# A change to a kernel

A Trainium2 kernel in raw Bass. Each change is traced through the code before it is run; then its result is given, and at the end why.

## The inputs

From the reference program:

~~~python
D_MODEL = 1024
BATCH = 1
SEQ = 512
DEPTH = 1
EPS = 1e-6
NEG_INF = -1e30
FORCE_SCORE = 1e4
N_BRANCH = 3
GMLP_WIDTH = 1024
GMLP_GROUPS = 4
GMLP_GROUP_DIM = GMLP_WIDTH // GMLP_GROUPS
GMLP_CHUNK = 128
NSA_HEADS = 16
NSA_KV_GROUPS = 4
NSA_HEAD_DIM = 64
NSA_HPG = NSA_HEADS // NSA_KV_GROUPS
NSA_Q_WIDTH = NSA_HEADS * NSA_HEAD_DIM
NSA_KV_WIDTH = NSA_KV_GROUPS * NSA_HEAD_DIM
CMP_BLOCK = 32
CMP_STRIDE = 16
CMP_HIDDEN = 256
SEL_BLOCK = 64
SEL_TOP_N = 16
WINDOW = 512
NSA_Q_CHUNK = 64
RNN_WIDTH = 1024
RNN_HEADS = 16
RNN_HEAD_DIM = RNN_WIDTH // RNN_HEADS
CONV_WIDTH = 4
LRU_C = 8.0
D_FF = -(-8 * D_MODEL // (3 * 256)) * 256
IN_SPLITS = (GMLP_WIDTH, GMLP_WIDTH, NSA_Q_WIDTH, 6 * NSA_KV_WIDTH, N_BRANCH * NSA_HEADS, RNN_WIDTH, RNN_WIDTH, N_BRANCH * D_MODEL)
D_IN = sum(IN_SPLITS)
DEPTH_2 = 2
HEAD_DIM = 64
N_HEADS_A = 8
N_HEADS_B = 8
N_KV_HEADS_B = 2
DILATED_BRANCHES = ((128, 1), (512, 4), (2048, 16))
WINDOW_B = 128
REL_BUCKETS = 32
RWKV_HEAD = 64
def setup_inputs(seed=0):
    out = dict(first_inputs(seed))
    for name, value in second_inputs(seed + 1).items():
        if name != "x":
            out[name + "_2"] = value
    return out
def setup_inputs(seed=0):
    import zlib
    import numpy as np
    out = dict(_drawn_inputs(seed))
    spreads = {}
    factors = {'gmlp_ln_b': 2.707,
     'nsa_pe_k': 8.0,
     'rnn_ba': 4.947,
     'rnn_bx': 3.595,
     'attn_sink_2': 8.0,
     'rk_gn_w_2': 2.744,
     'rk_gn_b_2': 6.57,
     'rk_w1_2': 6.127,
     'rk_w2_2': 5.954}
    for name, (base, spread) in spreads.items():
        noise = np.random.default_rng([zlib.crc32(name.encode()), seed]).standard_normal(out[name].shape)
        drawn = base * np.exp(spread * noise) if base else spread * noise
        out[name] = __import__('jax').numpy.asarray(drawn.astype(out[name].dtype))
    for name, factor in factors.items():
        out[name] = (out[name] * factor).astype(out[name].dtype)
    return out
~~~

## The kernel

This version passes the check below. Parts that the changes do not touch are left out, as marked.

~~~python
import math
import numpy as np
import concourse.bass as bass
from concourse import mybir
F32 = mybir.dt.float32
F32R = mybir.dt.float32r
BF16 = mybir.dt.bfloat16
ALU = mybir.AluOpType
ACT = mybir.ActivationFunctionType
AX = mybir.AxisListType
P = 128
S = 512
# ... lines 13 to 29 left out
CH = 64
NCH = S // CH
# ... lines 32 to 91 left out
    def at(self, *event):
        if self.counting:
            return self.values.get(event)
        return self.values[event]
# ... lines 96 to 98 left out
    def wait_ge(self, mark):
        if mark is None or self.signals.counting:
            return
        sem, value = mark
        if self.met.get(sem.name, 0) < value:
            self.met[sem.name] = value
            self.e.wait_ge(sem, value)
    def up(self, name, *events, by=1):
        s = self.signals
        s.counts[name] = s.counts.get(name, 0) + by
        self.newest = (s.semaphore(name), s.counts[name])
        for event in events:
            s.values[event] = self.newest
        return self.newest[0], by
# ... lines 113 to 122 left out
def memory(nc, I, out):
    g = Core()
    g.I, g.out, g.sig = I, out, Signals(nc)
    g.at = g.sig.at
    base = -(-nc.sbuf_base // 64) * 64
    g.psum = [nc.alloc_psum_tensor(f"bank{i}", [P, 512], F32) for i in range(4)]
    g.psum_pair = nc.alloc_psum_tensor("banks4_5", [P, 1024], F32)[:, :]
    g.psum += [g.psum_pair[:, 0:512], g.psum_pair[:, 512:1024]]
    g.psum += [nc.alloc_psum_tensor(f"bank{i}", [P, 512], F32) for i in range(6, 8)]
    g.bank_of, g.bank_last, g.turn, g.rotating = {}, {}, 0, ROT
    def area(name, at, n, dtype=F32):
# ... lines 134 to 167 left out
    g.vec, at = {}, 0
# ... lines 169 to 282 left out
        at = W0 + layer * 2 * NB * S
# ... lines 284 to 288 left out
    R = Core()
    g.R = R
    a = Shelf("rwkv", W0, 3 * NB * S + 4 * S)
    R.kv = a.take(2 * NB * S).rearrange("p (a b s) -> p a b s", a=2, s=S)
    R.rT = a.take3(NB, S)
    R.kT, R.vT = R.kv[:, 0], R.kv[:, 1]
    R.hT = R.vT
    R.lw, R.la = a.take(S), a.take(S)
    R.tg = a.take3(2, S)
    W3 = W0 + a.size
    R.mixes = [pair(f"mix{j}", W3 + 2 * j * NB * S, NB * S) for j in range(2)]
    a = Shelf("rwkv_in", W3 + 4 * NB * S, 48 + 3 * S)
    R.own = a.take(48)
    R.raw = [a.take(S) for _ in range(3)]
    R.small = pair("mix_small", W3 + 4 * NB * S + a.size, 3 * S)
    R.kept = three(x_area, S)
    R.AR = [g.slots[(PIECE0["w_ro"] + (j + 1) % 3) % RING].rearrange("p (d c a t) -> p d c a t", d=2, a=2, t=CH) for j in range(3)]
    R.BR = [x_area[:, 2048 * j:2048 * (j + 1)].rearrange("p (a u t) -> p a u t", a=2, t=CH) for j in range(2)]
    a = Shelf("scan_a", SLOT0, 3 * UNIT)
    R.LK = a.take(2048).rearrange("p (a u t) -> p a u t", a=2, t=CH)
    R.X = a.take3(2 * NCH, CH)
    lows = [area(f"scan_low{j}", SLOT0 + 3 * UNIT + (SPLIT0["w_ro"] + j) % 3 * UNIT, UNIT) for j in range(3)]
    R.Y, R.XT = three(lows[0], CH), [three(q, CH) for q in lows[1:]]
    a = Shelf("scan_head", W3 + 2 * NB * S, 2 * NB * S)
    R.eye, R.centre = a.take(CH), a.take(CH)
    R.rm = a.take(S)
    R.wd = [a.take3(2, P) for _ in range(2)]
    R.halves = a.take(48)
    R.w0h, R.a0h, R.ka2, R.omka = R.halves[:, 0:16], R.halves[:, 16:32], R.halves[:, 32:40], R.halves[:, 40:48]
    R.kkh = a.take(8)
    R.kk = a.take(S)
    R.sg, R.ta, R.kd = (a.take3(2, S) for _ in range(3))
    R.e1 = a.take(1056)
    ed = [R.e1[:, 522 * d:522 * d + 522] for d in range(2)]
    R.e0 = three(R.e1[:, 0:1044], 522)[:, :, 1:521].rearrange("p d (c t) -> p d c t", t=65)[:, :, :, 0:CH]
    R.e1s = [three(ed[0][:, 2:522], 65)[:, :, 0:CH], three(ed[1][:, 0:520], 65)[:, :, 0:CH]]
    R.wcs = [a.take3(2, NCH) for _ in range(3)]
    R.BB, R.KB = (a.take3(2, S) for _ in range(2))
    a = Shelf("scan_b", W3, 2 * NB * S)
    R.LM = [a.take3(2 * NCH, CH) for _ in range(2)]
    R.G1, R.TBK = [a.take3(2 * NCH, CH) for _ in range(2)], [a.take3(4 * NCH, CH) for _ in range(2)]
    R.TB, R.TK = [q[:, 0:2 * NCH] for q in R.TBK], [q[:, 2 * NCH:4 * NCH] for q in R.TBK]
    a = Shelf("scan_c", W3 + 4 * NB * S, END - W3 - 4 * NB * S)
    R.wg = [a.take3(2, P) for _ in range(2)]
    R.lm = a.take(2 * 6 * CH).rearrange("p (d l a) -> p d l a", d=2, l=6)
    R.mM = a.take(4 * CH).rearrange("p (d a t) -> p d a t", d=2, a=2)
    assert 48 <= a.top - 16 * CH and a.top <= 48 + 3 * S
    R.TV = [a.take3(NCH, CH) for _ in range(2)]
    R.U, R.SA, R.Sb, R.Sw = (a.take3(2, CH) for _ in range(4))
    R.oS, R.sq = a.take3(2, S), a.take(S)
    R.ys = pair("rwkv_y", W0, NB * S)
    heads_at = W3 + 2 * NB * S
    R.apart = {"ro_unit0": pair("ro_unit0", heads_at + 1208 + S, UNIT), "ro_unit2": pair("ro_unit2", W3 + 4 * UNIT, UNIT),
               "ro_unit3": pair("ro_unit3", W3, UNIT)}
    R.sqs = [R.sq, R.KB[:, 1, :]]
    late_rates = area("last_gate", W0 + 3 * NB * S, 2 * S)
    R.gates = {NB - 2: R.kd, NB - 1: three(late_rates, S)}
# ... lines 346 to 353 left out
    R.t = outcome("rwkv_out", ("w_ro",), NB, "mlp1", "w_m110", rwkv_out, rwkv_gains, g.M[1].hs, stage="rwkv_out")
# ... lines 355 to 359 left out
def bank(g, pe, key, i=None):
    if i is None:
        i = g.turn % g.rotating
        g.turn += 1
    if i in g.bank_last:
        pe.wait_ge(g.at("drained", g.bank_last[i]))
    g.bank_last[i] = key
    g.bank_of[key] = i
    return g.psum[i]
def filled(g, lane, key):
    lane.wait_ge(g.at("filled", key))
    return g.psum[g.bank_of[key]]
# ... lines 372 to 393 left out
def act_unit(g, act, s):
# ... lines 395 to 401 left out
    act.e.activation(halves(g, s)[0], raw, ACT.Copy).then_inc(*act.up("act_unit_high", ("high", s)))
# ... lines 403 to 410 left out
def gemm_steps(name, kt, blocks):
    last = GROUP_END[GROUP_OF[name]]
    for nb in blocks:
# ... lines 414 to 420 left out
        yield "block", nb
        yield from late
def token_steps(name, sets):
    last = GROUP_END[GROUP_OF[name]]
    for n in range(sets):
        for k in range(1, NB, 2):
            s = SPLIT0[name] + (n * NB + k) // 2 + 3
            if k == NB - 1:
                for qt in range(QT):
                    yield "block", (n, qt)
# ... lines 431 to 435 left out
        ps = bank(g, pe, key)
# ... lines 437 to 482 left out
def out_steps(name, kt, last):
    for f in range(2 * kt):
# ... lines 485 to 487 left out
        if f == kt - 1 or (f == 2 * kt - 1 and not last):
            for q in range(QT):
                yield "block", (f // kt, q)
def seam_steps(name, kt):
    last = SPLIT0[name] + kt - 1
    apart = {kt - 6: last, kt - 4: last + 1, kt - 2: last + 2} if kt == NB else {kt - 3: last, kt + 1: last + 1, kt + 2: last + 2}
    for f in range(2 * kt - 8):
# ... lines 495 to 499 left out
        if f == kt - 1:
            for q in range(QT):
                yield "block", (0, q)
def half_of(n):
    return slice(n * 512, n * 512 + 512)
# ... lines 505 to 537 left out
def pe_half_block(g, pe, t, nb, half):
    key, s, at = (t.next, nb), SPLIT0[t.next] + nb, 2 * P * half
    ps = g.psum[g.bank_of[key]] if half else bank(g, pe, key)
# ... lines 541 to 594 left out
        ps = bank(g, pe, ("turned", t.nx, q, c))
# ... lines 596 to 678 left out
    ps = filled(g, dve, (t.last, (n, q)))
# ... lines 680 to 774 left out
def high_part(g, act, key, src, part):
    act.e.activation(part[0], src, ACT.Copy).then_inc(*act.up("act_part_high", ("part_high", key)))
# ... lines 777 to 782 left out
def drain_copy(g, lane, key, dst, src, *events, last=True):
    events = events + ((("drained", key),) if last else ())
    if lane.name == "act":
        return lane.e.activation(dst, src, ACT.Copy).then_inc(*lane.up("act_drained", *events))
# ... lines 787 to 801 left out
        ps = bank(g, pe, ("mixed", fb))
# ... lines 803 to 847 left out
def dve_front(g, dve):
# ... lines 849 to 861 left out
    dve.e.tensor_scalar(g.bdm, g.bd, 1.0 / CH, None, ALU.mult).then_inc(*dve.up("dve_consts", ("bdm",)))
# ... lines 863 to 869 left out
    sums = L.row_sums.rearrange("p (q n) -> p n q", n=2)
# ... lines 871 to 893 left out
        ps = filled(g, dve, ("mixed", fb))
# ... lines 895 to 901 left out
    L, I = g.L1, g.I
# ... lines 903 to 921 left out
    ps = bank(g, pe, "gates")
# ... lines 923 to 932 left out
    ps = bank(g, pe, "gates_t")
# ... lines 934 to 951 left out
def act_nsa_in(g, act):
    L = g.L1
    fence(g, act, "front")
    for what, i in gemm_steps("w_q", NB, range(NB)):
        if what == "unit":
            act_unit(g, act, i)
        elif turns(i) == "act":
            act.e.activation(L.qT[:, i, :], filled(g, act, ("w_q", i))[:, :], ACT.Copy, scale=0.125).then_inc(
                *act.up("act_drained", ("drained", ("w_q", i))))
    for dst, src in ((L.maskb, g.tri), (L.identb, g.ident)):
        act.e.activation(dst, src, ACT.Copy).then_inc(*act.up("act_masks", ("nsa_masks",)))
# ... lines 963 to 970 left out
    ps = filled(g, act, "gates_t")
# ... lines 972 to 994 left out
    L, I = g.L1, g.I
# ... lines 996 to 1029 left out
    ps = bank(g, pe, "kc")
# ... lines 1031 to 1041 left out
    ps = bank(g, pe, "vc")
# ... lines 1043 to 1050 left out
        ps = bank(g, pe, ("cmp", qt))
# ... lines 1052 to 1061 left out
        ps = filled(g, act, ("hid", c))
# ... lines 1063 to 1080 left out
def dve_compress(g, dve):
    L, sm = g.L1, g.L1.sm
    ps = filled(g, dve, "kc")
# ... lines 1084 to 1092 left out
        ps = filled(g, dve, ("cmp", qt))
# ... lines 1094 to 1097 left out
    for qt in range(QT):
        pc = L.Pc[:, qt]
        dve.wait_ge(g.at("cmp", qt))
        dve.e.tensor_reduce(sm[:, qt, 0, :], pc, AX.X, ALU.max).then_inc(*dve.up("dve_cmp"))
# ... lines 1102 to 1115 left out
def dve_compress_weights(g, dve, qt):
# ... lines 1117 to 1119 left out
    dve.e.tensor_reduce(sm[:, 1, :], pc, AX.X, ALU.add).then_inc(*dve.up("dve_cmp"))
# ... lines 1121 to 1134 left out
    at = 0
# ... lines 1136 to 1165 left out
def pe_nsa_scores(g, pe, n, i):
# ... lines 1167 to 1173 left out
    for qt, at in score_blocks(i):
        for ps in banks:
            end_of = at + (qt + 1) * P
            pe.e.matmul(ps[:, end_of - P:end_of], L.identb, L.maskb, start=at == 0, stop=False, skip_group_check=True)
    for qt, at in score_blocks(i):
        w = (qt + 1) * P
        if hh >= 2:
            qh, ql = (q[:, hh, qt * P:(qt + 1) * P] for q in L.qs)
            for q, k in ((qh, kh), (qh, kl), (ql, kh)):
                for par, ps in enumerate(banks):
                    rows = slice(64 * par, 64 * par + 64)
                    m = pe.e.matmul(ps[:, at:at + w], q[rows, :], k[rows, 0:w], start=False, stop=q is ql, skip_group_check=True)
            continue
        for par, ps in enumerate(banks):
            rows = slice(64 * par, 64 * par + 64)
# ... lines 1189 to 1193 left out
        ps = bank(g, pe, ("pt", n, i, par))
        for kt, at in weight_blocks(i):
# ... lines 1196 to 1205 left out
    for kt, at in weight_blocks(i):
# ... lines 1207 to 1215 left out
        ps = bank(g, pe, ("cpt", hh, par))
# ... lines 1217 to 1228 left out
def pe_nsa(g, pe):
    for qt in range(QT):
        pe.wait_ge(g.at("drained", ("w_vt", (0, qt))))
    for n, (hh, br) in enumerate(NSA_JOBS):
        o = g.psum[6 + hh % 2]
# ... lines 1234 to 1253 left out
        ps = filled(g, act, ("score", n, i, par))
        act.wait_ge(g.at("maximum", n, par, SCORE_SETS[i][-1]))
        for qt, at in score_blocks(i):
# ... lines 1257 to 1292 left out
def dve_nsa_maxima(g, dve, n, i):
    for par in range(2):
        ps = filled(g, dve, ("score", n, i, par))
        if n >= 3:
            dve.wait_ge(g.at("weights_read", n - 3))
        for qt, at in score_blocks(i):
            dve.e.tensor_reduce(g.L1.nm[:, n % 3, par, qt, 0:1], ps[:, at:at + (qt + 1) * P], AX.X, ALU.max, negate=True).then_inc(
# ... lines 1300 to 1350 left out
def pe_gates(g, pe, nb):
# ... lines 1352 to 1354 left out
    for j, w in enumerate((L.bda, L.bdx)):
        ps = bank(g, pe, ("ri", nb, j))
        for par in range(2):
            half = slice(64 * par, 64 * par + 64)
# ... lines 1359 to 1374 left out
        at = j * NB + nb
# ... lines 1376 to 1389 left out
def act_rglru(g, act):
# ... lines 1391 to 1403 left out
    for what, i in gemm_steps("w_xr", NB, range(NB)):
# ... lines 1405 to 1411 left out
        act.e.activation(L.xs[i % 2][:, 3:S + 3], filled(g, act, ("w_xr", i))[:, :], ACT.Copy).then_inc(
# ... lines 1413 to 1507 left out
    L, I = g.L1, g.I
# ... lines 1509 to 1571 left out
    ps = filled(g, dve, key)
# ... lines 1573 to 1690 left out
    ps = bank(g, pe, "vb")
# ... lines 1692 to 1699 left out
def act_attn_in(g, act):
    A = g.A
    fence(g, act, "ffn")
    for what, i in gemm_steps("w_a2", NB, range(14)):
        if what == "unit":
            act_unit(g, act, i)
        elif turns(i) == "act":
            ps = filled(g, act, ("w_a2", i))
            if i < 8:
                act.e.activation(A.qT[:, i, :], ps[:, :], ACT.Copy, scale=0.125).then_inc(
# ... lines 1710 to 1763 left out
        at = half_of(half)
        ps = filled(g, dve, ("bv", half))
# ... lines 1766 to 1768 left out
    A, I = g.A, g.I
# ... lines 1770 to 1792 left out
def pe_attn_scores(g, pe, n, i):
# ... lines 1794 to 1798 left out
    for qt, at in attn_blocks(n, i):
        a0, a1 = keys(n, qt)
        for par, ps in enumerate(banks):
            rows = slice(64 * par, 64 * par + 64)
# ... lines 1803 to 1807 left out
        ps = bank(g, pe, ("apt", n, i, par))
        for kt, at in attn_blocks(n, i):
# ... lines 1810 to 1818 left out
    for kt, at in attn_blocks(n, i):
# ... lines 1820 to 1893 left out
        for qt, at in attn_blocks(n, i):
# ... lines 1895 to 1923 left out
def dve_attn_weighted(g, dve, n, qt):
    A = g.A
    for par in range(2):
        pb = A.Pb[2 * (n % 3) + par][:, qt, slice(*keys(n, qt))]
# ... lines 1928 to 1960 left out
def pool_attn(g, pool):
    A = g.A
    for n in range(NB):
        pool.wait_ge(g.at("afactors", n))
        for par in range(2):
            pb = A.Pb[2 * (n % 3) + par][:, QT - 1, slice(*keys(n, QT - 1))]
# ... lines 1967 to 2057 left out
    return cols(g.R.mixes[WIDE[c][1]], k) if c in WIDE else cols(g.R.small, k % 3)
def mix_sum(g, c, k):
    return g.R.raw[k % 3] if c in WIDE else g.R.kept[:, k, :]
def pe_side_gemm(g, pe, name, blocks, part, ready, after=None):
    banks = [bank(g, pe, (name, nb)) for nb in blocks]
    for k in range(NB):
        for nb, ps in zip(blocks, banks):
# ... lines 2065 to 2090 left out
def act_mix_own(g, act, c, k):
    R, m = g.R, 8 * c + k
# ... lines 2093 to 2096 left out
        before = (c, k - 3) if k >= 3 else ({2: 0, 3: 2}.get(c), (6, 7, 5)[k])
# ... lines 2098 to 2103 left out
    act.e.activation(mix_sum(g, c, k), R.hT[:, k, :], ACT.Copy, scale=R.own[:, m:m + 1]).then_inc(*act.up("act_mix", ("mix_own", c, k)))
# ... lines 2105 to 2109 left out
        before = (c, k - 3) if k >= 3 else ({4: 1, 5: 4}.get(c), (6, 7, 5)[k])
# ... lines 2111 to 2114 left out
    R, m = g.R, 8 * c + k
# ... lines 2116 to 2139 left out
def act_rwkv_in(g, act, first):
    R = g.R
# ... lines 2142 to 2147 left out
    for c, (name, _) in WIDE.items():
# ... lines 2149 to 2167 left out
        for what, i in gemm_steps(name, NB, range(n)):
# ... lines 2169 to 2172 left out
            dst, f = {1: (R.lw, ACT.Tanh), 4: (R.la, ACT.Copy), 5: (R.tg[:, i, :], ACT.Sigmoid)}[small]
# ... lines 2174 to 2176 left out
    R = g.R
# ... lines 2178 to 2215 left out
def pool_rwkv_in(g, pool, first):
    R, I = g.R, g.I
# ... lines 2218 to 2220 left out
    for dst, src in ((R.eye, I["eyes"][:, 0:CH]), (R.centre, I["eyes"][:, CH:P]), (R.rm, I["starts"][0, :].partition_broadcast(P))):
# ... lines 2222 to 2233 left out
def chunks(ap):
    return ap.rearrange("p (c t) -> p c t", t=CH)
def packed(ap):
    return ap.rearrange("p (a b) -> p a b", b=CH)
def both(ap):
    return ap.unsqueeze(1).broadcast_to((P, 2, S))
def pe_heads(pe, out, left, right, start=True, stop=True, cross=0):
    for h in range(2):
        rows, to = slice(64 * h, 64 * h + 64), slice(64 * (h ^ cross), 64 * (h ^ cross) + 64)
        m = pe.e.matmul(out[to], left[rows], right[rows], start=start, stop=stop, skip_group_check=True)
    return m
def slot(d, c, h):
    return 8 * d + c // 2 * 2 + h
def by_two(ap, j):
    return ap.rearrange("p (n j) t -> p j n t", j=2)[:, j]
def pe_quarter(pe, out, left, right, frm, to, start=True, stop=True):
    rows, into = slice(64 * frm, 64 * frm + 64), slice(64 * to, 64 * to + 64)
    return pe.e.matmul(out[into], left[rows], right[rows], start=start, stop=stop, skip_group_check=True)
def block(ps, n):
    return ps[:, n * CH:(n + 1) * CH]
def pe_to_pairs(g, pe, key, left, right):
    banks = [bank(g, pe, key + (h,)) for h in range(2)]
    for u in range(2 * NCH):
        for h in range(2):
            m = pe_quarter(pe, block(banks[h], u // 2), left[:, u, :], right[:, u, :], h, u % 2)
    m.then_inc(*pe.up("pe_inverse", ("filled", key + (0,)), ("filled", key + (1,))))
def pe_to_heads(g, pe, key, left, right, cross=0):
    banks = [bank(g, pe, key + (j,)) for j in range(2)]
    for u in range(2 * NCH):
        for h in range(2):
            n = slot(u // NCH, u % NCH, h)
            m = pe_quarter(pe, block(banks[u % 2], u // 2), left[:, n, :], right(n), u % 2, h ^ cross)
    m.then_inc(*pe.up("pe_inverse", ("filled", key + (0,)), ("filled", key + (1,))))
def pe_last_turned(g, pe, key, left, right):
    banks = [bank(g, pe, key + (d,)) for d in range(2)]
    for u in range(2 * NCH):
        m = pe_heads(pe, block(banks[u // NCH], u % NCH), left[:, u, :], right[:, u, :], cross=1)
    m.then_inc(*pe.up("pe_inverse", ("filled", key + (0,)), ("filled", key + (1,))))
def pe_turned_pairs(g, pe, key, src):
    banks = [bank(g, pe, key + (j,)) for j in range(2)]
# ... lines 2274 to 2282 stand in the diff
    for b in range(-2, NB - 1):
        running = {k: stage(b + ahead) for k, (stage, ahead) in plan.items() if stage and 0 <= b + ahead < NB}
        for k in ORDER[lane.name]:
            if k in running:
                next(running[k], None)
        for rest in running.values():
            for _ in rest:
                pass
def pe_head(g, pe, b):
    R = g.R
    lw, la = R.lw, R.la
    for event in (("drained", ("w_rw", 0)), ("drained", ("w_ra", 0))):
        pe.wait_ge(g.at(*event))
    ps = bank(g, pe, ("kk2", b))
    pe.wait_ge(g.at("kk_square", b))
    pe.e.matmul(ps[:, :], g.bd, R.kk, start=True, stop=True, skip_group_check=True).then_inc(*pe.up("pe_head", ("filled", ("kk2", b))))
    yield
    pe.wait_ge(g.at("wd", b))
    for d in range(2):
        own, other = slice(64 * d, 64 * d + 64), slice(64 - 64 * d, 128 - 64 * d)
        ps = bank(g, pe, ("decay_in", b, d))
        pe.e.matmul(ps[:, :], R.wd[b % 2][own, 0, :], lw[own], start=True, stop=True, skip_group_check=True).then_inc(
            *pe.up("pe_head", ("filled", ("decay_in", b, d))))
        ps = bank(g, pe, ("rate_in", b, d))
# ... lines 2307 to 2311 left out
def act_head(g, act, b):
    R = g.R
# ... lines 2314 to 2327 left out
    act.e.activation(R.kk, R.kk, ACT.Exp, scale=-0.5).then_inc(*act.up("act_head", ("kk_inverse", b)))
    yield
    for d in range(2):
        at = slice(8 * d + b, 8 * d + b + 1)
# ... lines 2332 to 2343 left out
    act.e.activation(R.kd, R.ta, ACT.Identity, scale=R.ka2[:, b:b + 1], bias=R.omka[:, b:b + 1]).then_inc(*act.up("act_head", ("kd_factor", b)))
# ... lines 2345 to 2355 left out
    for d in range(2):
        last = R.e1s[d][:, :, 0:1] if d else R.e1s[d][:, :, CH - 1:CH]
        act.e.activation(R.wcs[b % 3][:, d, :].unsqueeze(2), last, ACT.Copy).then_inc(*act.up("act_head", ("wc", b)))
    yield
    act.e.activation(R.sg, R.sg, ACT.Exp, scale=DECAY).then_inc(*act.up("act_head", ("e2", b)))
    yield
def dve_head(g, dve, b):
    R = g.R
    kT, rT = R.kT[:, b, :], R.rT[:, b, :]
    ps = filled(g, dve, ("kk2", b))
# ... lines 2366 to 2402 left out
    for d in range(2):
        dve.e.scalar_tensor_tensor(R.AR[b % 3][:, d, :, 0, :], chunks(R.kk), -2.0, R.e0[:, d], ALU.mult, ALU.mult).then_inc(
# ... lines 2405 to 2414 left out
def pool_head(g, pool, b):
    R = g.R
# ... lines 2417 to 2420 left out
    for d in range(2):
        pool.wait_ge(g.at("e1", b, d))
        pool.e.tensor_tensor(R.AR[b % 3][:, d, :, 1, :], chunks(R.rT[:, b, :]), R.e1s[d], ALU.mult).then_inc(
            *pool.up("pool_head", ("rho", b)))
        yield
def pe_rows(g, pe, b):
    R = g.R
    for d in range(2):
# ... lines 2429 to 2431 left out
        for src, ps in zip((R.BB, R.KB), banks):
            for n in range(NCH // 2):
# ... lines 2434 to 2438 left out
    for c in range(NCH):
        for h in range(2):
            m = pe_quarter(pe, block(banks[h], c // 2), R.vT[:, b, c * CH:(c + 1) * CH], R.centre, h, c % 2)
# ... lines 2442 to 2444 left out
        ps = bank(g, pe, ("bonus", b, e))
# ... lines 2446 to 2449 left out
def act_rows(g, act, b):
    R, o = g.R, b % 2
# ... lines 2452 to 2458 left out
    for h in range(2):
        key = ("tv", b, h)
        drain_copy(g, act, key, by_two(R.TV[o], h), packed(filled(g, act, key)[:, 0:256]), key)
    yield
def dve_rows(g, dve, b):
    R = g.R
    for e in range(2):
        ps = filled(g, dve, ("bonus", b, e))
# ... lines 2467 to 2470 left out
        dve.e.tensor_tensor(dst, R.vT[:, b, :], ps[:, :], ALU.mult).then_inc(
            *dve.up("dve_middle", ("bonus", b), ("drained", ("bonus", b, e))))
        yield
def pe_middle(g, pe, b):
    R, o = g.R, b % 2
    AR, XT = R.AR[b % 3], R.XT[o]
    for d in range(2):
        pe.wait_ge(g.at("bb", b))
        pe.wait_ge(g.at("kb", b))
        pe.wait_ge(g.at("minus_kk", b))
        pe.wait_ge(g.at("rho", b))
        for q in range(2):
            banks = [bank(g, pe, ("products", b, d, q, h)) for h in range(2)]
            for e, src in enumerate((R.BB, R.KB)):
                for c in range(4 * q, 4 * q + 4):
                    right = AR[:, d, c].rearrange("p a t -> p (a t)")
                    at = (2 * e + c // 2 % 2) * P
                    for h in range(2):
                        m = pe_quarter(pe, banks[h][:, at:at + P], src[:, d, c * CH:(c + 1) * CH], right, h, c % 2)
# ... lines 2490 to 2501 stand in the diff
                pe.wait_ge(g.at("masked", b, 1, d))
                pe.wait_ge(g.at("x", b, 0, d))
            else:
                pe.wait_ge(g.at("y", b, 1, d))
            ps = bank(g, pe, (name, b, 1, d))
            for u in range(8 * d, 8 * d + 8):
                m = pe_heads(pe, ps[:, u % 8 * CH:(u % 8 + 1) * CH], left[:, u, :], right[:, u, :])
# ... lines 2509 to 2515 stand in the diff
        yield
# ... lines 2517 to 2528 stand in the diff
            pe_to_pairs(g, pe, ("x", b, level), XT, R.Y)
        else:
            pe_last_turned(g, pe, ("xt", b, level), R.Y, XT)
        yield
def act_middle(g, act, b):
    R, o = g.R, b % 2
    def whole(name, dst, d, level):
        key = (name, b, level, d)
        drain_copy(g, act, key, dst[:, 8 * d:8 * d + 8, :], packed(filled(g, act, key)[:, :]), key)
    def both(key, place):
        for j in range(2):
            k = key + (j,)
            drain_copy(g, act, k, place(j), packed(filled(g, act, k)[:, :]), k)
# ... lines 2542 to 2551 stand in the diff
        yield from both(("xt", b, level), lambda j: R.XT[o][:, 8 * j:8 * j + 8, :])
        if level == 2:
            yield from both(("g1", b), lambda j: by_two(R.G1[o], j))
def dve_middle(g, dve, b):
    R, o = g.R, b % 2
    for d in range(2):
        for q in range(2):
            if b:
                dve.wait_ge(g.at("masked", b - 1, 5, d))
                for j in range(2):
                    dve.wait_ge(g.at("filled", ("g1", b - 1, j)))
            if b >= 2:
                dve.wait_ge(g.at("advanced", b - 2))
            for h in range(2):
                key = ("products", b, d, q, h)
                u = slice(8 * d + 4 * q + h, 8 * d + 4 * q + 4, 2)
                prod = filled(g, dve, key)[:, :].rearrange("p (e n a t) -> p a e n t", e=2, n=2, a=2)
                for a, dst in ((0, R.LK), (1, R.BR[o])):
                    mask = R.mM[:, d, a, :].unsqueeze(1).unsqueeze(1).broadcast_to((P, 2, 2, CH))
                    dve.e.tensor_tensor(dst[:, :, u, :], prod[:, a], mask, ALU.mult).then_inc(
                        *dve.up("dve_middle", ("masked_products", b, d), ("drained", key)))
# ... lines 2573 to 2578 stand in the diff
            *dve.up("dve_middle", ("y", b, 1, d), ("drained", ("y", b, 1, d))))
        yield
    for level in range(2, 6):
        for j in range(2):
            key = ("y", b, level, j)
            dve.e.tensor_tensor(by_two(R.Y, j), packed(filled(g, dve, key)[:, :]), R.eye.unsqueeze(1).broadcast_to((P, NCH, CH)),
                                ALU.add).then_inc(*dve.up("dve_middle", key, ("drained", key)))
            yield
def pool_middle(g, pool, b):
    R, o = g.R, b % 2
    def masked(level, d):
        u = slice(8 * d, 8 * d + 8)
        if level >= 2:
            for j in range(2):
                pool.wait_ge(g.at("filled", ("y", b, level - 2, j)) if level > 2 else g.at("xt", b, 0, d))
        pool.e.tensor_tensor(R.LM[level % 2][:, u, :], R.LK[:, 0, u, :], R.lm[:, d, level, :].unsqueeze(1).broadcast_to((P, NCH, CH)),
                             ALU.mult).then_inc(*pool.up("pool_middle", ("masked", b, level, d)))
    for d in range(2):
        u = slice(8 * d, 8 * d + 8)
        pool.wait_ge(g.at("masked_first", b, d))
        if b:
            for j in range(2):
                pool.wait_ge(g.at("filled", ("y", b - 1, 5, j)))
        masked(0, d)
        yield
        pool.wait_ge(pool.newest)
        if b >= 2:
            pool.wait_ge(g.at("advanced", b - 2))
        pool.e.tensor_tensor(R.XT[o][:, u, :], R.LM[0][:, u, :], R.eye.unsqueeze(1).broadcast_to((P, NCH, CH)), ALU.add).then_inc(
            *pool.up("pool_middle", ("xt", b, 0, d)))
        yield
    for level in range(1, 6):
        for d in range(2):
            masked(level, d)
            yield
def pe_advance(g, pe, b):
# ... lines 2615 to 2621 stand in the diff
        if i:
            pe.wait_ge(g.at("o_added", b, i - 1))
# ... lines 2624 to 2644 stand in the diff
        for d, c, h, n in heads:
            m = pe_quarter(pe, answer[h], XT[:, 8 * d + c, :], R.U[:, d, :] if i else G1[:, 8 * d + c, :], 1 - h, c % 2,
                           start=i == 0, stop=False)
# ... lines 2648 to 2655 stand in the diff
            for d, c, h, n in heads:
                pe_quarter(pe, change[1 - c % 2], TK[:, n, :], TV[:, n % 8, :], c % 2, h, start=False, stop=False)
            for d, c, h, n in heads:
# ... lines 2659 to 2665 stand in the diff
    R, o, wc = g.R, b % 2, g.R.wcs[b % 3]
    steps = g.psum_pair.rearrange("p (k x) -> p k x", k=2)
    before, answer, change = (steps[:, :, j * CH:(j + 1) * CH] for j in range(3))
    dve.wait_ge(g.at("wc", b))
    for i in range(NCH):
        if i:
            dve.wait_ge(g.at("filled", ("as", b, i)))
            dve.e.tensor_tensor(R.U, before, R.G1[o][:, i:2 * NCH - i:2 * NCH - 1 - 2 * i, :], ALU.add).then_inc(
                *dve.up("dve_advance", ("u", b, i)))
            if i < NCH - 1:
                dve.wait_ge(g.at("state", b, i - 1))
                w = wc.rearrange("p d c -> p (d c)")[:, i:2 * NCH - i:2 * NCH - 1 - 2 * i].unsqueeze(2).broadcast_to((P, 2, CH))
                dve.e.tensor_tensor(R.Sw, R.Sb, w, ALU.mult).then_inc(*dve.up("dve_advance", ("carried", b, i)))
        yield
        dve.wait_ge(g.at("filled", ("sa", b, i)))
        dve.e.tensor_copy(R.SA, answer).then_inc(*dve.up("dve_advance", ("sa", b, i)))
        yield
        if i < NCH - 1:
# ... lines 2684 to 2686 left out
            for d in range(2):
                c = (i, NCH - 1 - i)[d]
                new = change[:, 1 - c % 2, :]
                if i:
                    dve.e.scalar_tensor_tensor(R.Sb[:, d, :], new, wc[:, d, c:c + 1], R.Sw[:, d, :], ALU.mult, ALU.add).then_inc(
                        *dve.up("dve_advance", ("state", b, i)))
                else:
                    dve.e.tensor_scalar(R.Sb[:, d, :], new, wc[:, d, c:c + 1], None, ALU.mult).then_inc(
# ... lines 2695 to 2697 left out
    ps = bank(g, pe, ("variance", b, d), i)
# ... lines 2699 to 2702 left out
    ps = bank(g, pe, ("o_gate", b, d), i)
    pe.wait_ge(g.at("wg", b))
    pe.e.matmul(ps[:, :], g.R.wg[b % 2][:, d, :], g.R.tg[:, d, :], start=True, stop=True, skip_group_check=True).then_inc(
        *pe.up("pe_tail", ("filled", ("o_gate", b, d))))
def pe_tail(g, pe, b):
    for d in range(2):
        pe_variance(g, pe, b, d)
        yield
    for d in range(2):
        pe_gate(g, pe, b, d)
    pe.mark("wg_read", b)
    yield
def y_part(g, b):
    return ("w_ro", b), g.R.rT[:, b, :], cols(g.R.ys, b)
def act_tail(g, act, b):
    R = g.R
    act.wait_ge(g.at("advanced", b))
    if b:
# ... lines 2721 to 2727 stand in the diff
            act_ro_unit(g, act, 0)
        act.wait_ge(g.at("o_copied", b))
        if d:
            act.wait_ge(g.at("o_scaled", b, 0))
        elif b:
            act.wait_ge(g.at("o_scaled", b - 1, 1))
        act.e.activation(R.sq, R.oS[:, d, :], ACT.Square).then_inc(*act.up("act_tail", ("o_square", b, d)))
        yield
        act.e.activation(R.sq, filled(g, act, ("variance", b, d))[:, :], ACT.Ln, bias=g.eps[:, 1:2]).then_inc(
            *act.up("act_tail", ("drained", ("variance", b, d))))
        yield
        act.wait_ge(act.newest)
        act.e.activation(R.sq, R.sq, ACT.Exp, scale=-0.5).then_inc(*act.up("act_tail", ("o_root", b, d)))
        yield
def dve_tail(g, dve, b):
    R = g.R
    for d in range(2):
        dve.wait_ge(g.at("o_root", b, d))
        dve.e.tensor_tensor(R.oS[:, d, :], R.oS[:, d, :], R.sq, ALU.mult).then_inc(*dve.up("dve_tail", ("o_scaled", b, d)))
# ... lines 2747 to 2750 left out
    dve.e.scalar_tensor_tensor(R.oS, R.oS, g.vec["gn_w"][:, b:b + 1], R.kv[:, :, b, :], ALU.mult, ALU.add).then_inc(
        *dve.up("dve_tail", ("o_bonus", b)))
    yield
    dve.wait_ge(g.at("o_bonus", b))
    for d in range(2):
        ps = filled(g, dve, ("o_gate", b, d))
        dve.e.scalar_tensor_tensor(R.oS[:, d, :], R.oS[:, d, :], g.vec["gn_b"][:, b:b + 1], ps[:, :], ALU.add, ALU.mult).then_inc(
            *dve.up("dve_tail", ("o_gated", b), ("drained", ("o_gate", b, d))))
        yield
def pool_tail(g, pool, b):
    R = g.R
# ... lines 2762 to 2765 left out
    pool.e.tensor_tensor(R.rT[:, b, :], R.oS[:, 0, :], R.oS[:, 1, :], ALU.add).then_inc(*pool.up("pool_tail", ("o_sum", b)))
# ... lines 2767 to 2769 left out
def pe_scan(g, pe, first):
    fence(g, pe, "rwkv_in")
    g.rotating = SCAN_ROT
    stages(pe, first_head(lambda b: pe_head(g, pe, b), first), lambda b: pe_rows(g, pe, b), lambda b: pe_middle(g, pe, b),
           lambda b: pe_advance(g, pe, b), lambda b: pe_tail(g, pe, b))
# ... lines 2775 to 2777 left out
def act_scan(g, act, first):
    fence(g, act, "rwkv_in")
    stages(act, first_head(lambda b: act_head(g, act, b), first), lambda b: act_rows(g, act, b), lambda b: act_middle(g, act, b),
           None, lambda b: act_tail(g, act, b))
    act_last(g, act)
def dve_scan_set(g, dve):
    R = g.R
# ... lines 2785 to 2790 left out
def dve_scan(g, dve, first):
# ... lines 2792 to 2794 left out
    stages(dve, first_head(lambda b: dve_head(g, dve, b), first), lambda b: dve_rows(g, dve, b), lambda b: dve_middle(g, dve, b),
           lambda b: dve_advance(g, dve, b), lambda b: dve_tail(g, dve, b))
# ... lines 2797 to 2804 left out
def pe_ro(g, pe, n, k, q, first, last):
    R, f = g.R, n * NB + k
    key, s = ("w_ro", (n, q)), SPLIT0["w_ro"] + f // 2
    ps = bank(g, pe, key, 4 * n + q) if k == first else g.psum[4 * n + q]
# ... lines 2809 to 2826 left out
def pe_last(g, pe):
    R, b = g.R, NB - 1
    advance = pe_advance(g, pe, b)
# ... lines 2830 to 2869 left out
    R, b, t = g.R, NB - 1, g.R.t
# ... lines 2871 to 2896 left out
def ro_free(unit):
    b = NB - 1
    turned = ("filled", ("xt", b, 5, 1))
    return {0: (("bb", b), ("kb", b)), 1: (turned, ("advanced", b - 1)), 2: (("advanced", b - 1),), 3: (turned,),
            4: (("unit_read", SPLIT0["w_ro"] + 1),), 5: (("advanced", b),), 6: (turned,), 7: (("unit_read", SPLIT0["w_ro"] + 2),)}[unit]
def act_ro_unit(g, act, unit):
# ... lines 2903 to 2907 left out
    act.e.activation(halves(g, s)[0], raw, ACT.Copy).then_inc(*act.up("act_unit_high", ("high", s)))
def act_gate_copy(g, act, b, d):
    key = ("o_gate", b, d)
    drain_copy(g, act, key, g.R.gates[b][:, d, :], filled(g, act, key)[:, :], ("gate_kept", b, d))
def act_roots_of(g, act, b):
    sqs = g.R.sqs
    for d in range(2):
        act.e.activation(sqs[d], filled(g, act, ("variance", b, d))[:, :], ACT.Ln, bias=g.eps[:, 1:2]).then_inc(
            *act.up("act_tail", ("drained", ("variance", b, d))))
    yield
    for d in range(2):
        act.wait_ge(g.at("drained", ("variance", b, d)))
        act.e.activation(sqs[d], sqs[d], ACT.Exp, scale=-0.5).then_inc(*act.up("act_tail", ("o_root", b, d)))
    yield
def act_last(g, act):
    R, b = g.R, NB - 2
    act.wait_ge(g.at("o_sum", b - 1))
# ... lines 2925 to 2931 stand in the diff
        act.wait_ge(g.at(*event))
    for d in range(2):
        act.e.activation(R.sqs[d], R.oS[:, d, :], ACT.Square).then_inc(*act.up("act_tail", ("o_square", b, d)))
    act.wait_ge(g.at("filled", ("bonus", b + 1, 1)))
    for d in range(2):
        act_gate_copy(g, act, b, d)
    roots = act_roots_of(g, act, b)
    next(roots)
    for d in range(2):
        act_gate_copy(g, act, b + 1, d)
    act_ro_unit(g, act, 2)
    next(roots)
    act_ro_unit(g, act, 3)
    act_ro_unit(g, act, 6)
    act.wait_ge(g.at("o_sum", b))
    high_part(g, act, *y_part(g, b))
    end(g, act, "scan")
# ... lines 2949 to 2956 stand in the diff
    act_ro_unit(g, act, 4)
    next(roots)
    act_ro_unit(g, act, 5)
    act.wait_ge(g.at("o_sum", b))
    high_part(g, act, *y_part(g, b))
    act_ro_unit(g, act, 7)
    act_unit(g, act, SPLIT0["w_m110"])
    act_unit(g, act, SPLIT0["w_m110"] + 1)
    fence(g, act, "scan")
    act_seam(g, act, R.t, [("block", (0, q)) for q in range(QT)])
    end(g, act, "rwkv_out")
def dve_last_scaled(g, dve, b, d):
    R = g.R
    dve.wait_ge(g.at("o_root", b, d))
    dve.e.tensor_tensor(R.oS[:, d, :], R.oS[:, d, :], R.sqs[d], ALU.mult).then_inc(*dve.up("dve_tail", ("o_scaled", b, d)))
def dve_last_bonus(g, dve, b):
    R = g.R
    dve.wait_ge(g.at("o_scaled", b, 1))
    dve.e.scalar_tensor_tensor(R.oS, R.oS, g.vec["gn_w"][:, b:b + 1], R.kv[:, :, b, :], ALU.mult, ALU.add).then_inc(
        *dve.up("dve_tail", ("o_bonus", b)))
def dve_last_gated(g, dve, b, d):
    R = g.R
    dve.wait_ge(g.at("o_bonus", b))
    dve.wait_ge(g.at("gate_kept", b, d))
    dve.e.scalar_tensor_tensor(R.oS[:, d, :], R.oS[:, d, :], g.vec["gn_b"][:, b:b + 1], R.gates[b][:, d, :], ALU.add, ALU.mult).then_inc(
        *dve.up("dve_tail", ("o_gated", b)))
def dve_last_sum(g, dve, b):
    R = g.R
    dve.wait_ge(g.at("o_gated", b))
    dve.e.tensor_tensor(R.rT[:, b, :], R.oS[:, 0, :], R.oS[:, 1, :], ALU.add).then_inc(*dve.up("dve_tail", ("o_sum", b)))
# ... lines 2987 to 3002 left out
    steps(1)
    dve_last_gated(g, dve, b, 0)
    steps(1)
    dve_last_gated(g, dve, b, 1)
    steps(1)
    dve_last_sum(g, dve, b)
    steps(1)
    low_unit(g, dve, s + 3)
    steps(1)
    low_part(g, dve, *y_part(g, b))
    steps(1)
    low_unit(g, dve, s + 6)
    for _ in advance:
        pass
    end(g, dve, "scan")
def dve_rwkv_out(g, dve):
# ... lines 3019 to 3026 stand in the diff
    for d in range(2):
        dve_last_scaled(g, dve, b, d)
    dve_last_bonus(g, dve, b)
    for d in range(2):
        dve_last_gated(g, dve, b, d)
    dve_last_sum(g, dve, b)
    low_part(g, dve, *y_part(g, b))
    low_unit(g, dve, s + 5)
    low_unit(g, dve, s + 7)
    fence(g, dve, "scan")
    for half in range(2):
        dve.wait_ge(g.at("x_back", half))
    dve_seam(g, dve, R.t, [("block", (0, q)) for q in range(QT)] + [("unit", s + NB), ("unit", s + NB + 1)])
    end(g, dve, "rwkv_out")
def pool_x_back(g, pool, half):
    q = slice(2 * half, 2 * half + 2)
# ... lines 3043 to 3050 left out
def pool_rwkv_out(g, pool):
    b = NB - 1
    pool.wait_ge(g.at("landed", PIECE0["w_ro"] + 2))
    for event in (("advanced", b), ("state", b, NCH - 2), ("o_gated", b - 1)):
# ... lines 3055 to 3130 left out
    R = g.R
# ... lines 3132 to 3180 left out
def program(nc, I, out):
# ... lines 3182 to 3187 left out
    with nc.Block() as block:
        block.tensor(lambda e: pe_program(g, Lane("pe", e, g.sig)))
        block.scalar(lambda e: act_program(g, Lane("act", e, g.sig)))
        block.vector(lambda e: dve_program(g, Lane("dve", e, g.sig)))
        block.gpsimd(lambda e: pool_program(g, Lane("pool", e, g.sig)))
        block.sync(lambda e: sp_program(g, Lane("sp", e, g.sig)))
# ... lines 3194 to 3206 left out
def _constants():
    c = {}
    f = np.float32
    c["ident"] = np.eye(P, dtype=f)
    i = np.arange(P)
    c["tri"] = np.where(i[None, :] <= i[:, None], 0.0, NEG).astype(f)
    c["bd"] = np.kron(np.eye(2), np.ones((64, 64))).astype(f)
# ... lines 3214 to 3223 left out
    s, t = np.arange(CH)[:, None], np.arange(CH)[None, :]
    lv = [(s // n + 1 == t // n) & (s // (2 * n) == t // (2 * n)) for n in (1,) + LEVELS]
    lv = [[np.tile(m, (2, 1)) for m in ms] for ms in (lv, [m.T for m in lv])]
    eye = np.eye(CH)
    c["eyes"] = np.tile(np.concatenate([eye, eye - 1.0 / CH], 1), (2, 1)).astype(f)
# ... lines 3229 to 3232 left out
    c["starts"] = (np.arange(S) % CH > 0).astype(f).reshape(1, -1)
    return c
def _layout(x):
# ... lines 3236 to 3264 left out
    for layer in range(2):
        for j in range(2):
            half = slice(j * MLP // 2, (j + 1) * MLP // 2)
# ... lines 3268 to 3294 left out
    I = {n: nc.dram_tensor(f"in_{n}", a.shape, mybir.dt.from_np(a.dtype), kind="ExternalInput").ap()
         for n, a in arrays.items()}
# ... lines 3297 to 3302 left out
~~~

## The check

Each version is built for the chip and then run in the instruction-level simulator with its race detector on. The run must end, and the outputs must be finite and agree with the reference within bounds. A version can fail by a data race, a semaphore race, a deadlock, NaN or inf, wrong values, a read of memory that it has not written, or a refusal by the build. The simulator fills memory that was never written with NaN and refuses most reads of bytes that still belong to an earlier tile. The race detector takes semaphore waits and drains, with what follows from them, as order. Queue order serves between TensorE's matmuls and transposes, except in the row-tile case below; on another engine it does not order a compute instruction's write after an earlier compute instruction's read, whatever the distance. It also counts as data races, when nothing orders them, two engines on one PSUM bank and 32-partition quadrant, reads included; two matmuls from different row tiles of one tiling mode into one bank and quadrant; and two Pool instructions in which different Q7 cores both read or both write the same 16 partitions, the cores being counted from each operand's start partition. A wait on an engine's compute instruction covers its earlier compute instructions. Most reads of SBUF or PSUM bytes last written under another tensor's name are refused, padding included.

## Change 1, to the kernel above

~~~diff
--- before.py
+++ after.py
@@ -2274,9 +2274,9 @@
     for n in range(NCH):
         m = pe.e.transpose(banks[n // 4][:, n % 4 * P:(n % 4 + 1) * P], src[:, 2 * n:2 * n + 2, :].rearrange("p a t -> p (a t)"), g.ident)
     m.then_inc(*pe.up("pe_inverse", ("filled", key + (0,)), ("filled", key + (1,))))
-ORDER = {"pe": "mmmaatmahramarmamratmmamhammahamrtammamamaamamatamaahmmaamaram",
-         "act": "tthtttrrmrrmthrthmmhhtmmhhtmmhmmmrmmmahhhmmhhmmmmmmm",
-         "dve": "ammmmmammamhaatamamaahmmattarrttammhahaharhaammahahahahmmatmhahhaa",
+ORDER = {"pe": "mmmaatmahraaramratmmamhammahamrtammamamaamamatamaahmmaamaram",
+         "act": "tthtttrrrrthrthmmhhtmmhhtmmhmmmrmmmahhhmmhhmmmmmmm",
+         "dve": "ammmmmammamhaatammmamaahmmattarrttammhahaharhaammahahahahmmatmhahhaa",
          "pool": "mmrmmmmmmmrtmmmttmhhmmhah"}
 def stages(lane, head, rows, middle, advance, tail):
     plan = {"a": (advance, 0), "t": (tail, -1), "h": (head, 2), "m": (middle, 1), "r": (rows, 1)}
@@ -2490,12 +2490,7 @@
             m.then_inc(*pe.up("pe_products", ("filled", ("products", b, d, q, 0)), ("filled", ("products", b, d, q, 1))))
             yield
     for d in range(2):
-        ps = bank(g, pe, ("x", b, 0, d))
         pe.wait_ge(g.at("xt", b, 0, d))
-        for c in range(NCH):
-            m = pe_heads(pe, ps[:, c * CH:(c + 1) * CH], XT[:, 8 * d + c, :], R.eye)
-        m.then_inc(*pe.up("pe_inverse", ("filled", ("x", b, 0, d))))
-        yield
     for name, left, right in (("y", R.LM[1], R.X), ("x", XT, R.Y)):
         for d in range(2):
             if name == "y":
@@ -2509,7 +2504,7 @@
             m.then_inc(*pe.up("pe_inverse", ("filled", (name, b, 1, d))))
             yield
     for level in range(2, 6):
-        for j in range(2):
+        for j in (1, 0):
             pe.wait_ge(g.at("masked", b, level, j))
             pe.wait_ge(g.at("x", b, level - 1, j))
         pe_to_heads(g, pe, ("y", b, level), R.LM[level % 2], lambda n: R.X[:, n, :])
@@ -2517,12 +2512,12 @@
         pe_turned_pairs(g, pe, ("xt", b, level - 1), R.X)
         yield
         if level == 3:
-            for j in range(2):
+            for j in (1, 0):
                 pe.wait_ge(g.at("tv", b, j))
                 pe.wait_ge(g.at("masked_products", b, j))
             pe_to_heads(g, pe, ("g1", b), R.LK[:, 1], lambda n: R.TV[o][:, n % 8, :], cross=1)
             yield
-        for j in range(2):
+        for j in (1, 0):
             pe.wait_ge(g.at("y", b, level, j))
             pe.wait_ge(g.at("xt", b, level - 1, j))
         if level < 5:
@@ -2542,10 +2537,9 @@
             yield
     if b >= 2:
         act.wait_ge(g.at("advanced", b - 2))
-    for level in range(2):
-        for d in range(2):
-            whole("x", R.X, d, level)
-            yield
+    for d in range(2):
+        whole("x", R.X, d, 1)
+        yield
     for level in range(1, 6):
         if 1 < level < 5:
             yield from both(("x", b, level), lambda j: by_two(R.X, j))
@@ -2573,6 +2567,11 @@
                     if a == 0:
                         dve.mark("masked_first", b, d)
                 yield
+    for d in range(2):
+        u = slice(8 * d, 8 * d + 8)
+        dve.wait_ge(g.at("xt", b, 0, d))
+        dve.e.transpose(R.X[:, u, :], R.XT[o][:, u, :]).then_inc(*dve.up("dve_middle", ("x", b, 0, d)))
+        yield
     for d in range(2):
         ps = packed(filled(g, dve, ("y", b, 1, d))[:, :])
         dve.e.tensor_tensor(R.Y[:, 8 * d:8 * d + 8, :], ps, R.eye.unsqueeze(1).broadcast_to((P, NCH, CH)), ALU.add).then_inc(
@@ -2615,7 +2614,12 @@
     R, o = g.R, b % 2
     AR, BR, XT, G1, TB, TK, TV = R.AR[b % 3], R.BR[o], R.XT[o], R.G1[o], R.TB[o], R.TK[o], R.TV[o]
     before, answer, change = ([g.psum[4 + k][:, j * CH:(j + 1) * CH] for k in range(2)] for j in range(3))
-    O = [g.psum[6 + d] for d in range(2)]
+    def O(d, c):
+        return g.psum[6 + c // 4][:, (4 * d + c % 4) * CH:(4 * d + c % 4 + 1) * CH]
+    def pe_of_values(c, h):
+        n, frm, to = slot(0, c, h), slice(64 * (c % 2), 64 * (c % 2) + 64), slice(64 * h, 64 * h + 64)
+        out = g.psum[6 + c // 4][to].rearrange("p (d n t) -> p d n t", d=2, n=4)[:, :, c % 4]
+        pe.e.matmul(out, TV[frm, n, :], BR[frm, 1, n::8, :], start=True, stop=False, skip_group_check=True)
     for i in range(NCH):
         at = [(d, (i, NCH - 1 - i)[d]) for d in range(2)]
         heads = [(d, c, h, slot(d, c, h)) for d, c in at for h in range(2)]
@@ -2624,21 +2628,21 @@
             pe.wait_ge(g.at("state", b, i - 1))
             (d, c), (e, f) = at
             pe_heads(pe, before[d], AR[:, d, c, 0, :], R.Sb[:, d, :], stop=False, cross=1)
-            pe_heads(pe, block(O[e], f), R.Sb[:, e, :], AR[:, e, f, 1, :], stop=False)
+            pe_heads(pe, O(e, f), R.Sb[:, e, :], AR[:, e, f, 1, :], start=False, stop=False)
             pe_heads(pe, before[e], AR[:, e, f, 0, :], R.Sb[:, e, :], stop=False, cross=1).then_inc(
                 *pe.up("pe_advance", ("filled", ("as", b, i))))
-            pe_heads(pe, block(O[d], c), R.Sb[:, d, :], AR[:, d, c, 1, :], stop=False).then_inc(*pe.up("pe_advance", ("o_begun", b, i)))
+            pe_heads(pe, O(d, c), R.Sb[:, d, :], AR[:, d, c, 1, :], start=False, stop=False).then_inc(*pe.up("pe_advance", ("o_begun", b, i)))
         elif b:
             pe.wait_ge(g.at("o_copied", b - 1))
         yield
         if i:
             pe.wait_ge(g.at("u", b, i))
         else:
-            for j in range(2):
+            for j in (1, 0):
                 pe.wait_ge(g.at("g1", b, j))
                 pe.wait_ge(g.at("xt", b, 5, j))
                 pe.wait_ge(g.at("tv", b, j))
-            for d in range(2):
+            for d in (1, 0):
                 pe.wait_ge(g.at("tbk", b, d, 0))
                 pe.wait_ge(g.at("tbk", b, d, 1))
                 pe.wait_ge(g.at("masked_products", b, d))
@@ -2648,8 +2652,9 @@
         m.then_inc(*pe.up("pe_advance", ("filled", ("sa", b, i))))
         if i:
             pe.wait_ge(g.at("o_begun", b, i))
-        for d, c, h, n in heads:
-            pe_quarter(pe, block(O[d], c), TV[:, n % 8, :], BR[:, 1, n, :], c % 2, h, start=i == 0, stop=False)
+        for j in ((0, 1), (2,), (3,))[i] if i < 3 else ():
+            for c, h in ((j, 0), (j, 1), (NCH - 1 - j, 0), (NCH - 1 - j, 1)):
+                pe_of_values(c, h)
         yield
         pe.wait_ge(g.at("sa", b, i))
         if i < NCH - 1:
@@ -2659,7 +2664,7 @@
                 m = pe_quarter(pe, change[1 - c % 2], TB[:, n, :], R.SA[:, h, :], c % 2, h, start=False)
             m.then_inc(*pe.up("pe_advance", ("filled", ("ds", b, i))))
         for d, c, h, n in heads:
-            m = pe_quarter(pe, block(O[d], c), R.SA[:, h, :], BR[:, 0, n, :], c % 2, h, start=False)
+            m = pe_quarter(pe, O(d, c), R.SA[:, h, :], BR[:, 0, n, :], c % 2, h, start=False)
         m.then_inc(*pe.up("pe_advance", ("advanced", b), ("o_added", b, i)))
         yield
 def dve_advance(g, dve, b):
@@ -2721,7 +2726,7 @@
         act.wait_ge(g.at("o_sum", b - 1))
         high_part(g, act, *y_part(g, b - 1))
     for d in range(2):
-        act.e.activation(R.oS[:, d, :], g.psum[6 + d][:, :], ACT.Copy).then_inc(*act.up("act_tail", ("o_copied", b)))
+        act.e.activation(R.oS[:, :, d * S // 2:(d + 1) * S // 2], g.psum[6 + d].rearrange("p (d t) -> p d t", d=2), ACT.Copy).then_inc(*act.up("act_tail", ("o_copied", b)))
         yield
     for d in range(2):
         if d and b == NB - 3:
@@ -2925,7 +2930,7 @@
     high_part(g, act, *y_part(g, b - 1))
     act.wait_ge(g.at("advanced", b))
     for d in range(2):
-        act.e.activation(R.oS[:, d, :], g.psum[6 + d][:, :], ACT.Copy).then_inc(*act.up("act_tail", ("o_copied", b)))
+        act.e.activation(R.oS[:, :, d * S // 2:(d + 1) * S // 2], g.psum[6 + d].rearrange("p (d t) -> p d t", d=2), ACT.Copy).then_inc(*act.up("act_tail", ("o_copied", b)))
     act_ro_unit(g, act, 1)
     act.wait_ge(g.at("o_copied", b))
     for event in (("o_scaled", b - 1, 1), ("filled", ("products", b + 1, 1, 1, 1)), ("tokens", b + 1)):
@@ -2949,8 +2954,9 @@
 def act_rwkv_out(g, act):
     R, b = g.R, NB - 1
     act.wait_ge(g.at("advanced", b))
-    act.e.activation(R.oS[:, 0, :], g.psum[6][:, :], ACT.Copy).then_inc(*act.up("act_tail", ("o_copied", b, 0)))
+    act.e.activation(R.oS[:, :, 0:S // 2], g.psum[6].rearrange("p (d t) -> p d t", d=2), ACT.Copy).then_inc(*act.up("act_tail", ("o_copied", b, 0)))
     act.wait_ge(act.newest)
+    act.wait_ge(g.at("o_copied", b, 1))
     act.e.activation(R.sqs[0], R.oS[:, 0, :], ACT.Square).then_inc(*act.up("act_tail", ("o_square", b, 0)))
     roots = act_roots_of(g, act, b)
     next(roots)
@@ -3019,8 +3025,9 @@
     R, b, s = g.R, NB - 1, SPLIT0["w_ro"]
     dve.wait_ge(g.at("advanced", b))
     dve.wait_ge(g.at("o_sum", b - 1))
-    dve.e.tensor_copy(R.oS[:, 1, :], g.psum[7][:, :]).then_inc(*dve.up("dve_tail", ("o_copied", b, 1)))
+    dve.e.tensor_copy(R.oS[:, :, S // 2:S], g.psum[7].rearrange("p (d t) -> p d t", d=2)).then_inc(*dve.up("dve_tail", ("o_copied", b, 1)))
     dve.wait_ge(dve.newest)
+    dve.wait_ge(g.at("o_copied", b, 0))
     dve.wait_ge(g.at("o_scaled", b - 1, 1))
     dve.e.tensor_tensor(R.sqs[1], R.oS[:, 1, :], R.oS[:, 1, :], ALU.mult).then_inc(*dve.up("dve_tail", ("o_square", b, 1)))
     low_unit(g, dve, s + 4)
~~~

### Trace

1. Hunks, in order.
- `ORDER`: two `m` fewer for pe and act, two more for dve.
- `pe_middle`: the `("x", b, 0, d)` products (a rotating bank each) go. Only the wait on `("xt", b, 0, d)` stays.
- `pe_middle` levels: wait loops reversed.
- `act_middle`: only level 1 of `x` is copied by `whole`.
- `dve_middle`: `dve.e.transpose` writes `R.X[:, u, :]` from `R.XT[o]` and raises `("x", b, 0, d)`.
- `pe_advance`: `O(d, c)` now lies in bank `6 + c // 4`, columns `(4d + c%4)*64`. `pe_of_values` is new, with `start=True`. The state products get `start=False`. Value products are issued for j=0,1 at i=0, j=2 at i=1, j=3 at i=2.
- `act_tail`, `act_last`, `act_rwkv_out`, `dve_rwkv_out`: banks 6 and 7 are copied into half of the columns of both directions of `R.oS`. Two cross waits on `o_copied` are added.

2. `ORDER`: PE drops two yields in the `("x", b, 0, d)` loop and its string loses two `m`. ACT drops two `whole` yields and loses two. DVE gains two yields and `haatamam` becomes `haatmmmamam`. The first DVE `m` slots are four product masks, then two transposes that wait on Pool's `xt`, which needs `masked_first`, marked during the masks. Nothing there waits on a later DVE step. The interleaving with the other stages is not walked in full. No cycle is visible.

3. Does a Vector transpose give the 64x64 transpose that `R.X` needs? The Trainium skill's VectorE page says it handles 32x32 blocks only. `XT` at that moment is `LM[0] + eye`. Level 0 of `lv` keeps `s + 1 == t` with `s // 2 == t // 2`, so entries sit inside 2x2 cells. Off-diagonal 32x32 blocks are zero and each diagonal block stays where it is, for both halves of the partitions. The block transpose equals the full one. The operands are SBUF fp32 on matching partitions. The value question closes.

4. Who still reads `R.X` when DVE overwrites it for b? PE's `pe_turned_pairs(("xt", b-1, 4), R.X)` comes after the level 5 `y` of b-1, so Pool's wait on `("filled", ("y", b-1, 5, j))` does not cover it. DVE, however, has run `filled(g, dve, ("products", b, d, q, h))`. Those PE products are issued after all of the middle of b-1, and a wait on an engine's compute instruction covers its earlier compute instructions. ACT's old writes of `R.X` were waited for by PE through `("x", b-1, 4, j)` before `y` 5. The new reader, PE's `y` level 1, keeps its waits on `x` b 0 d and `masked` b 1 d. Closed.

5. ACT later overwrites `XT[o]` and `X`. ACT's `x` 1 copies wait for PE's filled `x` 1, behind PE's `y` 1, which waited for both transposes. Safe. Reversed wait loops request the same marks; the order of waiting changes nothing in what is covered by the end.

6. `O` addressing: d=0, c=0 is bank 6 columns 0:64; d=1, c=0 is bank 6 columns 256:320; d=0, c=7 is bank 7 columns 192:256; d=1, c=7 is bank 7 columns 448:512. `pe_of_values(c, h)` outputs two runs of 64 columns for d=0,1: 128 columns. Its moving side, `BR[frm, 1, n::8, :]` with n = `slot(0, c, h)` = `c // 2 * 2 + h`, takes slots n and n+8, which are the two directions of `slot`. `TV[frm, n]` has n below 8. Shapes fit, and the output stays inside one bank.

7. Row tiles at i=0. The loop takes j=0: (c,h) = (0,0), (0,1), (7,0), (7,1). Then j=1: (1,0), (1,1), (6,0), (6,1). Rows `frm` are `64 * (c % 2)`:
- (0,0): rows 0-63, bank 6, output partitions 0-63.
- (0,1): rows 0-63, bank 6, partitions 64-127.
- (7,h): rows 64-127, bank 7.
- (1,0): rows 64-127, bank 6, partitions 0-63.
- (6,0): rows 0-63, bank 7, partitions 0-63.
Is anything between (0,0) and (1,0)? `pe_of_values` has no `then_inc` and the loop has no wait. Both are 64x64 tiles of one mode, in different row tiles, writing bank 6 quadrants 0 and 1. The same holds for (7,0) and (6,0) in bank 7. The Trainium skill's PSUM page says that two TensorE writes from different row tiles of one tiling mode into one bank and quadrant collide, and that software must order them; queue order does not serve.

8. Did the earlier code have the same pair? At i=0 it wrote `block(O[0], 0)` from rows 0-63 and `block(O[1], 7)` from rows 64-127, in banks 6 and 7: one row tile per bank. From i=1 the state products (row tile h to h) were separated from the values by `o_begun`, and from the previous step by `o_added`. So the old layout kept row tiles apart where no wait stood; the new one does not.

9. Middle trip, i=1: after `o_begun`, values c=2 (rows 0-63, bank 6) and c=5 (rows 64-127, bank 7). Then `pe.wait_ge(g.at("sa", b, 1))`, which rests on `filled ("sa", b, 1)`, raised before the values. Next `O(0, 1)` gets the SA product from rows 64-127 in bank 6. Nothing orders it after c=2's write: a second cross-tile pair. At i=2, c=3 (rows 64-127) against the SA product of c=2 (rows 0-63) repeats it. At i=7 no values are issued and the waits `o_added`, `o_begun` separate the rest.

10. Written bits. `start=True` for c=1 clears bits over all of bank 6 in its quadrants, columns 0:64 included. The later `pe_quarter(pe, O(d, c), R.SA..., start=False)` for c=0 then finds clear bits and overwrites the value sum. At i=1 the start of c=2 does the same to c=1. The values would also be wrong, even with the row tiles ordered.

11. Copies: `R.oS[:, :, 0:256]` from bank 6 viewed (d, 256) matches the layout. In `act_rwkv_out` and `dve_rwkv_out` each lane issues its copy before waiting for the other's mark, so no circular wait appears.

12. Weighing: the pair (0,0) against (1,0) in step 7 occurs in the first `pe_advance` on every schedule and has no order at all, so the race detector is expected to meet it. The lost partial sums of step 10 would show only at the final comparison. The forecast is a data race on PSUM bank 6.

Verdict before the run: it fails with a data race (chance of passing: 4 in 100).

### Result

The version failed with a data race.

~~~text
PsumBankConflict: PSUM bank conflict (core 0): PE WRITE(bank6) and the earlier PE WRITE(bank6) both use PSUM bank 6, partitions 0-31, and nothing orders them: the earlier instruction is PE instruction #9445 and engine PE is only synchronized with PE instructions through #9408. PSUM collision: two Tensor Engine matmuls from different row tiles (stationary operands at SBUF partitions 0 and 64, tiling mode 64x64) write the same PSUM bank quadrant (partitions 0-63 and 0-63) without ordering. The PE array runs different row tiles of one tiling mode concurrently; on trn2 this is NRT error 1004 (PSUM_COLLISION) at 4 or more fp32 columns per matmul and silently wrong sums at 1-2 columns.
Prior Instruction I-11259 :  PE Matmult out=[dt.float32@bank6_set:[[512, 64], [256, 2], [1, 64]]] in=[dt.float32@x_51_set+1024:[[4096, 64], [512, 2], [1, 64]], dt.float32@scan_c_124_set+1536:[[5280, 64], [1, 64]]] start_tensor_calc=True stop_tensor_calc=False tile_size=(64, 64) tile_position=(0, 0) 
Current Instruction I-11263 :  PE Matmult out=[dt.float32@bank6_set+64:[[512, 64], [256, 2], [1, 64]]] in=[dt.float32@x_51_set+263168:[[4096, 64], [512, 2], [1, 64]], dt.float32@scan_c_124_set+339456:[[5280, 64], [1, 64]]] start_tensor_calc=True stop_tensor_calc=False tile_size=(64, 64) tile_position=(64, 0) 
~~~

## Trying a fix

Steps 7, 9 and 10 found it: I-11259 and I-11263 are (c,h) = (0,0) and (1,0), row tiles 0 and 64 in bank 6. Each step i below 4 should issue only chunks i and 7-i, matching its SA products' row tiles; start belongs to chunks 0 and 7 alone.

~~~diff
--- before.py
+++ after.py
@@ -2620,5 +2620,5 @@
         n, frm, to = slot(0, c, h), slice(64 * (c % 2), 64 * (c % 2) + 64), slice(64 * h, 64 * h + 64)
         out = g.psum[6 + c // 4][to].rearrange("p (d n t) -> p d n t", d=2, n=4)[:, :, c % 4]
-        pe.e.matmul(out, TV[frm, n, :], BR[frm, 1, n::8, :], start=True, stop=False, skip_group_check=True)
+        pe.e.matmul(out, TV[frm, n, :], BR[frm, 1, n::8, :], start=c in (0, NCH - 1), stop=False, skip_group_check=True)
     for i in range(NCH):
         at = [(d, (i, NCH - 1 - i)[d]) for d in range(2)]
@@ -2653,5 +2653,5 @@
         if i:
             pe.wait_ge(g.at("o_begun", b, i))
-        for j in ((0, 1), (2,), (3,))[i] if i < 3 else ():
+        for j in (i,) if i < NCH // 2 else ():
             for c, h in ((j, 0), (j, 1), (NCH - 1 - j, 0), (NCH - 1 - j, 1)):
                 pe_of_values(c, h)
~~~

Each bank now sees one value chunk per step, on the row tile of that step's SA products; `o_begun` and `o_added` separate the rest. Chunks 0 and 7 clear the bits once, so state or value, whichever comes first, overwrites its columns and later products add. Waits and yields are unchanged. The remaining risk is a hidden fault in the altered `ORDER` interleaving or in the left-out tail lines, which this run did not reach. Chance of passing: 82 in 100.

The patched version passed the check.

The patch cures the fault. The run confirms that both lines together pass race detector and comparison in the simulator; the patched version was not run on a chip, and the `start` line was not run alone. No wait was added, and both directions still share one product. Given up is the issuing ahead: chunks 1 to 6 now come one step later. The printed lines show no other such place.

## Why change 1 failed

The deciding rule is in the Trainium skill's PSUM page: TensorE writes from different row tiles of one tiling mode into one bank and quadrant must be ordered by software. The old layout was protected because, at i=0, c=0 wrote bank 6 and c=7 bank 7, and later `o_begun` and `o_added` stood between row tiles.

A second rule covers the sums: `start=True` clears the written bits of the whole bank in the quadrants written, so no start may come while another sum in that bank and quadrant still has products to add.

A chip could be harmed: nothing orders the two products, and each value product writes 128 fp32 columns, well above the width from which error 1004 is measured.

The trace in hindsight. Step 7 decided it, and steps 8 to 10 hold. One slip stands in step 2: "`haatamam` becomes `haatmmmamam`"; the printed DVE string turns it into `haatammmam`, still two `m` more. The failing run stopped before the further cross-tile pairs of step 9 and before the comparison that would show the lost sums of step 10; the patched version has neither. Its run keeps the transpose, the new column layout and the changed `ORDER`, so it settles the doubts of steps 2 to 4 for the simulator. Step 2 left the interleaving unwalked, and step 3 rests on the left-out load of `R.lm`.

To carry over. When row-tiled TensorE products are regrouped or their output moved to other PSUM banks, list row tile, bank and output partitions for each product. A wait separates two of them only if it covers the earlier one, which the `sa` wait of step 9 does not. Then check which `start=True` clears bits that an open sum in that bank and quadrant still needs.
